# Two-layer trunk: recurrent mixing, attention, memory attention and gated convolutional FFN

A Trainium2 kernel in Tile, and a series of changes to it. Each change is traced through the code, then its result is given.

Activations lie as 128 feature partitions by 512 tokens. Most matmul operands are split into an F32R high part and a low remainder, so that three TensorE products stand for one fp32 product. Python code, with generators interleaved by `weave` outside `ffn`, traces the phases: recurrent pairs through `prepare`, `front` and `back`, then `ffn`, then attention with memory reads, then `ffn` again. In `ffn`, each of 22 hidden tiles goes through `eight`, the direct product, or through `seven`, which forms a 2x2 block product (v and g rows, two K halves, two token halves) from seven block products, accumulated in PSUM tiles `a`, `b` and `c` and finished by `gated`. ScalarE and VectorE split operands and evacuate PSUM, and queues move weights and spilled tiles. Pools hand out slots by tag, and tracked reads and writes of each tile produce the semaphores that order the engines.

## The inputs

The reference program's inputs, by name, type and shape:

~~~text
x: float32 [1, 512, 1024]
mem: float32 [1, 256, 1024]
mem_norm: float32 [1024]
ln1: float32 [2, 1024]
ln2: float32 [2, 1024]
w_out: float32 [2, 1024, 1024]
w_mem_kv: float32 [2, 1024, 512]
ffn_in: float32 [2, 1024, 5632]
ffn_conv: float32 [2, 3, 2816]
ffn_conv_b: float32 [2, 2816]
ffn_out: float32 [2, 2816, 1024]
a_w_in: float32 [1, 1024, 2560]
a_mu_rkv: float32 [1, 3, 768]
a_mu_x: float32 [1, 3, 1024]
a_w0: float32 [1, 768]
a_w1: float32 [1, 1024, 64]
a_w2: float32 [1, 64, 768]
a_a0: float32 [1, 768]
a_a1: float32 [1, 1024, 64]
a_a2: float32 [1, 64, 768]
a_g1: float32 [1, 1024, 128]
a_g2: float32 [1, 128, 768]
a_k_k: float32 [1, 768]
a_k_a: float32 [1, 768]
a_r_k: float32 [1, 12, 64]
a_lnx_w: float32 [1, 768]
a_lnx_b: float32 [1, 768]
a_mu_v: float32 [0, 1024]
a_v0: float32 [0, 768]
a_v1: float32 [0, 1024, 32]
a_v2: float32 [0, 32, 768]
ln_kv: float32 [1024]
w_kv: float32 [1024, 1536]
b_w_in: float32 [1, 1024, 1024]
b_rel: float32 [1, 12, 320]
ln_f: float32 [1024]
~~~

## The kernel

This version passes the check below. Parts that the changes do not touch are left out, as marked.

~~~python
import math
from contextlib import ExitStack
import numpy as np
import concourse.bass as bass
import concourse.tile as tile
from concourse import mybir
from concourse._compat import with_exitstack
F32 = mybir.dt.float32
F32R = mybir.dt.float32r
AF = mybir.ActivationFunctionType
ALU = mybir.AluOpType
AX = mybir.AxisListType
I32 = mybir.dt.int32
PSUM = bass.MemoryType.PSUM
P = 128
S = 512
KD = 8
NPAIR = 6
NFF = 22
NMEM = 256
NCH = 8
RMS_EPS = 1e-6
LN_X_EPS = 64e-5
_VEC = [
# ... lines 25 to 32 left out
VOFF = {}
_o = 0
for _n, _c in _VEC:
    VOFF[_n] = (_o, _c)
    _o += _c
NVEC = _o
_CST = [("ident", 128), ("ones_d", 2), ("blk1", 128), ("blkc", 128), ("hs1", 2), ("hsm", 2),
        ("m1", 128), ("i64", 64), ("x0", 256)]
NCST0 = 130
COFF = {}
_o = 0
for _n, _c in _CST:
    COFF[_n] = (_o, _c)
    _o += _c
NCST = _o
def _constants():
    f = np.float32
    c = np.zeros((P, NCST), f)
    def put(name, a):
        o, n = COFF[name]
        c[:, o:o + n] = a
    i = np.arange(P)
    same = (i[:, None] // 64) == (i[None, :] // 64)
    put("ident", np.eye(P, dtype=f))
    put("ones_d", np.full((P, 2), 1.0 / 1024, f))
    put("blk1", same.astype(f))
    hs = ((i[:, None] // 64) == np.arange(2)[None, :]).astype(f)
    put("hs1", hs)
    put("hsm", hs / f(64))
    put("blkc", np.eye(P, dtype=f) - same.astype(f) / f(64))
    s = (i % 64)[:, None]
    t = np.arange(64)[None, :]
    put("m1", np.concatenate([(s < t), (s <= t)], axis=1).astype(f))
    put("i64", (s == t).astype(f))
    put("x0", (np.arange(32)[None, None, :] == 4 * np.arange(8)[None, :, None] + (i // 32)[:, None, None])
        .astype(f).reshape(P, 256))
    return c
def weave(gens, tc=None):
    live = [[g[0], float(g[1]), 0.0, 0.0, g[2] if len(g) > 2 else 0, None] for g in gens]
    now = 0.0
    while live:
# ... lines 74 to 86 left out
        if callable(y):
            e[5] = y
            continue
        cost, wait = y if isinstance(y, tuple) else (y, 0)
        now += cost
        e[2] += cost
        e[3] = now + wait
@with_exitstack
def trunk_kernel(ctx, tc, A, out):
    nc = tc.nc
    PE, V, SC, GP = nc.tensor, nc.vector, nc.scalar, nc.gpsimd
    cp = ctx.enter_context(tc.tile_pool(name="cp", bufs=1))
    wp = ctx.enter_context(tc.tile_pool(name="wp", bufs=3))
    dp = ctx.enter_context(tc.tile_pool(name="dp", bufs=1, space=bass.MemoryType.DRAM))
    banks = {}
    def open_banks(stack, **n):
        for k, b in n.items():
            banks[k] = stack.enter_context(tc.tile_pool(name="ps" + k, bufs=b, space=PSUM))
    open_banks(ctx, D=2)
    cst = cp.tile([P, NCST0], F32, name="cst")
    cs2 = []
    vec = cp.tile([P, NVEC], F32, name="vec")
    r1h = cp.tile([P, KD, S], F32R, name="r1h")
    r1l = cp.tile([P, KD, S], F32R, name="r1l")
    acc = cp.tile([P, S], F32, name="acc")
    rho = cp.tile([P, S], F32, name="rho")
    rc = cp.tile([P, 4], F32, name="rc")
    def C(name, lo=0, n=None):
        o, w = COFF[name]
        t, o = (cst, o) if o < NCST0 else (cs2[0], o - NCST0)
        return t[:, o + lo:o + lo + (w if n is None else n)]
    def Vc(name, i):
        return vec[:, VOFF[name][0] + i:VOFF[name][0] + i + 1]
    def ps_d(shape=(P, S)):
        return banks["D"].tile(list(shape), F32, name="psd", tag="psd")
    def ps_s(shape=(P, S)):
        return banks["S"].tile(list(shape), F32, name="pss", tag="pss")
    def ps_l(shape=(P, S)):
        return banks["L"].tile(list(shape), F32, name="psl", tag="psl")
    def ps_f(shape=(P, S)):
        return banks["F"].tile(list(shape), F32, name="psf", tag="psf")
    def ups():
        return ps_s((P, 8, 64))
    def open_tmp(stack, n):
        banks["tmp"] = stack.enter_context(tc.tile_pool(name="ep", bufs=n))
    def tmp(dt=F32, shape=(P, S)):
        return banks["tmp"].tile(list(shape), dt, name="tmp", tag="tmp")
    lo_on = [0]
    def split_w(raw, n, src=None):
        hi = wp.tile([P, 1024], F32R, name="whi", tag="whi")
        lo = wp.tile([P, 1024], F32R, name="wlo", tag="wlo")
        SC.copy(hi[:, :n], raw)
        if src is not None:
            SC.activation(lo[:, :n], raw, AF.Copy, scale=-1.0)
            GP.dma_start(lo[:, :n], src, accum_op=ALU.add)
        else:
            V.tensor_tensor(lo[:, :n], raw, hi[:, :n], op=ALU.subtract)
        return hi, lo
    def load_w(src, n=1024):
        raw = wp.tile([P, 1024], F32, name="wraw", tag="wraw", bufs=2)
        nc.sync.dma_start(raw[:, :n], src)
        return split_w(raw[:, :n], n, src if lo_on[0] else None)
    def mm3(ps, wh, wl, ah, al, start, stop):
        PE.matmul(ps, wh, ah, start=start, stop=False)
        PE.matmul(ps, wh, al, start=False, stop=False)
        PE.matmul(ps, wl, ah, start=False, stop=stop)
    K8 = list(range(8))
    def dense(ps, units, act, order=None, start=True, stop=True):
        ks = [(w, j, k) for w, kk in units for j, k in enumerate(kk)]
        if order is not None:
            ks = [next(q for q in ks if q[2] == k) for k in order]
        for n, ((wh, wl), j, k) in enumerate(ks):
            ah, al = act(k)
            PE.matmul(ps, wh[:, j * P:(j + 1) * P], ah, start=start and n == 0, stop=False)
            PE.matmul(ps, wh[:, j * P:(j + 1) * P], al, start=False, stop=False)
            if n % 3 == 2 or n == len(ks) - 1:
                yield 432 * (n % 3 + 1)
        for n, ((wh, wl), j, k) in enumerate(ks):
            PE.matmul(ps, wl[:, j * P:(j + 1) * P], act(k)[0], start=False, stop=stop and n == len(ks) - 1)
            if n % 4 == 3 or n == len(ks) - 1:
                yield 216 * (n % 4 + 1)
    def run(g):
        for y in g:
            assert not callable(y) or y()
    def pair_of(h_, l_):
        return lambda k: (h_[:, k], l_[:, k])
    def split_to(h_, l_, src):
        SC.copy(h_, src)
        V.tensor_tensor(l_, src, h_, op=ALU.subtract)
    def rsqrt_small(pool, a, n):
        r = pool.tile([P, 8], F32, name="rsq", tag="rsq")
        q = pool.tile([P, 8], F32, name="rsq2", tag="rsq2")
        V.tensor_scalar(r[:, :n].bitcast(I32), a.bitcast(I32), -0.5, 1597463007.0, op0=ALU.mult, op1=ALU.add)
        for _ in range(3):
            V.tensor_tensor(q[:, :n], r[:, :n], r[:, :n], op=ALU.mult)
            V.scalar_tensor_tensor(q[:, :n], q[:, :n], -0.5, a, op0=ALU.mult, op1=ALU.mult)
            V.scalar_tensor_tensor(r[:, :n], q[:, :n], 1.5, r[:, :n], op0=ALU.add, op1=ALU.mult)
        return r
    def norm_tile(src, m, gain, h_, l_):
        sq = acc if m == 0 else tmp()
        SC.activation(sq[:], src, AF.Square)
        if m:
            V.tensor_tensor(acc[:], acc[:], sq[:], op=ALU.add)
        if gain is not None:
            scaled_split(src, m, gain, h_, l_)
    def scaled_split(src, m, gain, h_, l_):
        SC.activation(h_[:, m], src, AF.Copy, scale=Vc(gain, m))
        V.scalar_tensor_tensor(l_[:, m], src, Vc(gain, m), h_[:, m], op0=ALU.mult, op1=ALU.subtract)
    def norm_rho(acc_, rho_, n=4, rc_=None):
        run(norm_steps(acc_, rho_, n, rc_))
    def norm_steps(acc_, rho_, n=4, rc_=None):
        ps = ps_s()
        for t in range(n):
            PE.matmul(ps[:, 2 * t:2 * t + 2], acc_[:, t * P:(t + 1) * P], C("ones_d"), start=True, stop=True)
        a = cp.tile([P, 8], F32, name="rha", tag="rha")
        V.tensor_scalar(a[:, :n], ps[:, 0:2 * n:2], RMS_EPS, None, op0=ALU.add)
        r = rsqrt_small(cp, a[:, :n], n)
        if rc_ is not None:
            V.tensor_copy(rc_[:, :n], r[:, :n])
        yield 0
        bc = tmp()
        V.tensor_copy(bc[:, :n * P].rearrange("p (t c) -> p t c", c=P), r[:, :n].unsqueeze(2).to_broadcast([P, n, P]))
        pt = ps_s()
        for t in range(n):
            PE.transpose(pt[:, t * P:(t + 1) * P], bc[:, t * P:(t + 1) * P], C("ident"))
        SC.copy(rho_, pt[:, :n * P])
    def mem_attention(l, score, cost, dst, pr_tile, pt_tile):
        prs, pts = {}, {}
        def rows(f, hh):
            st = cp.tile([P, 16], F32, name="mst", tag="mst", bufs=2)
# ... lines 217 to 261 left out
    def mem_cost(score):
        return 2 * (2 * (2 * score + 2 * 430) + 1720)
    def out_ahead(l, act, order, n, pre):
        for m in range(n):
            w = load_w(A["w_out"][l, m])
            ps = ps_d()
            pre.append((w, ps))
            yield from dense(ps[:], [(w, K8)], act, order=order, stop=False)
    def out_proj(l, act, gain, h_, l_, xT, order, pre=(), done=(), added=0):
        for m in range(KD):
# ... lines 272 to 274 left out
            if m < len(pre):
                w, ps = pre[m]
                run(dense(ps[:], [(w, K8)], act, order=[k for k in order if k not in done], start=False))
            else:
                w = load_w(A["w_out"][l, m])
                ps = ps_d()
                run(dense(ps[:], [(w, K8)], act, order=order))
            V.tensor_tensor(xT[:, m], xT[:, m], ps[:], op=ALU.add)
            norm_tile(xT[:, m], m, gain, h_, l_)
    SEVEN = [j for j in range(4, 18) if j % 3 != 0]
    HT = (slice(0, 256), slice(256, 512))
    def ffn(l, hp, ih, il, h_, l_, xT, after, last=None):
        f3h = hp.tile([P, NFF - 8, S], F32R, name="f3h")
        f3l = hp.tile([P, NFF - 8, S], F32R, name="f3l")
        xd = dp.tile([KD, P, S], F32, name="xd", tag="xd", bufs=2)
        act = pair_of(ih, il)
        def hid(j):
            return (h_[:, j], l_[:, j]) if j < 8 else (f3h[:, j - 8], f3l[:, j - 8])
        def low(k):
            return (f3h, f3l)[k // 2][:, 10 + 2 * (k % 2):12 + 2 * (k % 2)]
        def high(k):
            return xh[0][:, 2 * k:2 * k + 2]
        xh = []
        def B(r, c):
            return lambda k: (ih[:, 4 * r + k, HT[c]], il[:, 4 * r + k, HT[c]])
        def T(n):
            n -= 1
            return lambda k: (high(k)[:, n // 2, HT[n % 2]], low(k)[:, n // 2, HT[n % 2]])
        def sums(k):
            u, w = tmp(), tmp()
            for t_, q in ((u, k), (w, k + 4)):
                nc.sync.dma_start(t_[:], xd[q])
                SC.activation(t_[:], t_[:], AF.Copy, scale=Vc(f"ln2_{l}", q))
            t12, t34 = tmp(), tmp()
            V.tensor_tensor(t12[:, HT[0]], u[:, HT[1]], u[:, HT[0]], op=ALU.subtract)
            V.tensor_tensor(t34[:, HT[0]], w[:, HT[1]], u[:, HT[1]], op=ALU.subtract)
            V.tensor_tensor(t12[:, HT[1]], w[:, HT[1]], t12[:, HT[0]], op=ALU.subtract)
            V.tensor_tensor(t34[:, HT[1]], w[:, HT[0]], t12[:, HT[1]], op=ALU.subtract)
            for n, t_ in enumerate((t12, t34)):
                split_to(high(k)[:, n], low(k)[:, n], t_[:])
        def gated(j, g, v):
            c = tmp()
            SC.activation(c[:], g[:], AF.Identity, scale=Vc(f"cw2_{l}", j), bias=Vc(f"cb_{l}", j))
            V.scalar_tensor_tensor(c[:, 1:S], g[:, 0:S - 1], Vc(f"cw1_{l}", j), c[:, 1:S], op0=ALU.mult, op1=ALU.add)
            V.scalar_tensor_tensor(c[:, 2:S], g[:, 0:S - 2], Vc(f"cw0_{l}", j), c[:, 2:S], op0=ALU.mult, op1=ALU.add)
            SC.activation(c[:], c[:], AF.Gelu)
            V.tensor_tensor(c[:], v, c[:], op=ALU.mult)
            split_to(*hid(j), c[:])
        def eight(j):
            wg = load_w(A["ffn_in"][l, j, 0])
            wv = load_w(A["ffn_in"][l, j, 1])
            pg = ps_f()
            n = 0
# ... lines 328 to 335 left out
            gated(j, g, pv[:])
        def prod(ps, w, o, a, start=True):
            wh, wl = w
            for k in range(4):
                ws = slice(o + k * P, o + k * P + P)
                ah, al = a(k)
                PE.matmul(ps, wh[:, ws], ah, start=start and k == 0, stop=False, skip_group_check=not start)
                PE.matmul(ps, wh[:, ws], al, start=False, stop=False, skip_group_check=not start)
            for k in range(4):
                PE.matmul(ps, wl[:, o + k * P:o + k * P + P], a(k)[0], start=False, stop=k == 3,
                          skip_group_check=not start)
        def own(name, n):
            return tuple(hp.tile([P, n], F32R, name=name + q, tag=name + q) for q in "hl")
        def split2(w, raw):
            split_to(w[0][:], w[1][:], raw)
            return w
        def seven(j):
            rv = wp.tile([P, 1024], F32, name="wraw", tag="wraw", bufs=2)
            rg = hp.tile([P, 1024], F32, name="rg", tag="rg", bufs=2)
            nc.sync.dma_start(rv[:], A["ffn_in"][l, j, 1])
            nc.sync.dma_start(rg[:], A["ffn_in"][l, j, 0])
            one, two = slice(0, 512), slice(512, 1024)
            V.tensor_tensor(rg[:, one], rg[:, one], rg[:, two], op=ALU.add)
            wv = split_w(rv[:], 1024)
            w1 = split2(own("w1", 512), rg[:, one])
            w2 = split2(own("w2", 512), rg[:, two])
            V.tensor_tensor(rg[:, one], rg[:, one], rv[:, one], op=ALU.subtract)
            V.tensor_tensor(rg[:, two], rg[:, two], rg[:, one], op=ALU.subtract)
            V.tensor_tensor(rv[:, two], rv[:, two], rg[:, one], op=ALU.subtract)
            wx = split_w(rg[:], 1024)
            w4 = split2(own("w4", 512), rv[:, two])
            b, c = ps_d((P, 256)), ps_f((P, 256))
            v, g = tmp(), tmp()
            prod(b[:], wv, 0, B(0, 0))
            SC.copy(v[:, HT[0]], b[:])
            yield
            prod(c[:], w1, 0, T(1))
            prod(b[:], wx, 0, T(2), False)
            SC.copy(v[:, HT[1]], b[:])
            a = ps_f((P, 256))
            prod(a[:], wv, 512, B(1, 0))
            V.tensor_tensor(v[:, HT[0]], a[:], v[:, HT[0]], op=ALU.add)
            prod(b[:], wx, 512, T(3), False)
            SC.copy(g[:, HT[1]], b[:])
            V.tensor_tensor(g[:, HT[1]], c[:], g[:, HT[1]], op=ALU.add)
            V.tensor_tensor(g[:, HT[1]], g[:, HT[1]], rho[:, HT[1]], op=ALU.mult)
            yield
            prod(b[:], w2, 0, T(4), False)
            V.tensor_tensor(g[:, HT[0]], b[:], rho[:, HT[0]], op=ALU.mult)
            prod(c[:], w4, 0, B(1, 1), False)
            V.tensor_tensor(v[:, HT[1]], c[:], v[:, HT[1]], op=ALU.add)
            gated(j, g, v[:])
        for m in range(KD):
            GP.dma_start(xd[m], xT[:, m])
        xh.append(mid.tile([P, KD, S], F32R, name="xh", tag="xT"))
        rest = None
        for j in range(NFF):
            t = (seven if j in SEVEN else eight)(j)
            next(t)
            if rest is not None:
                run(rest)
                rest = None
# ... lines 398 to 405 left out
            if j == SEVEN[-1] + 1:
                xT = mid.tile([P, KD, S], F32, name="xT", tag="xT")
# ... lines 408 to 424 left out
    HS = (top, bot)
    mid = ctx.enter_context(tc.tile_pool(name="mid", bufs=1))
    xT = mid.tile([P, KD, S], F32, name="xT", tag="xT")
# ... lines 428 to 433 left out
    lp = actx.enter_context(tc.tile_pool(name="lp", bufs=1))
    cs2.append(lp.tile([P, NCST - NCST0], F32, name="cs2"))
    kmT0 = lp.tile([P, 2, NMEM], F32, name="kmT0")
    vm0 = lp.tile([P, 2, 256], F32, name="vm0")
    vm = {0: vm0}
    kv1 = dp.tile([2, P, 2, 256], F32, name="kv1", tag="kv1")
    gsh = lp.tile([P, S], F32R, name="gsh")
    gsl = lp.tile([P, S], F32R, name="gsl")
    zw = lp.tile([P, S], F32R, name="zw")
    E = lp.tile([P, NCH, 65], F32, name="E")
    Tts = [lp.tile([P, NCH, 64], F32, name=f"Tt{n_}") for n_ in range(3)]
    om = lp.tile([P, 18], F32, name="om")
    blk1 = lp.tile([P, P], F32R, name="blk1")
    zs = lp.tile([P, S], F32R, name="zs")
    kneg = lp.tile([P, 6], F32, name="kneg")
    oka, kah = (lp.tile([P, 6], F32, name=n_) for n_ in ("oka", "kah"))
    aw0h = lp.tile([P, 12], F32, name="aw0h")
    kp = actx.enter_context(tc.tile_pool(name="kp", bufs=1))
    def kt_(name, shape=(P, S), bufs=None, dt=F32):
        if bufs is None:
            return kp.tile(list(shape), dt, name=name, tag=name)
        return kp.tile(list(shape), dt, name=name, tag=name, bufs=bufs)
    def flat(t, n):
        return t[:].rearrange("p a b c -> p (a b c)").rearrange("p (m s) -> p m s", m=n)
    def bc8(ap):
        return ap.unsqueeze(1).to_broadcast([P, 8, 64])
    def lora_load(idx):
        raw = wp.tile([P, 1024], F32, name="wraw", tag="wraw", bufs=2)
        nc.sync.dma_start(raw[:], A["lora"][idx])
        return raw
# ... lines 464 to 476 left out
    for u in range(2):
        nc.sync.dma_start(memT[u], A["memT"][:, 4 * u:4 * u + 4])
    GP.memset(acc[:, 0:1], 0.0)
    SC.activation(acc[:, 0:1], acc[:, 0:1], AF.Tanh)
    GP.memset(E[:, :, 0:1], 1.0)
    for t_ in Tts:
        for h in range(2):
            GP.memset(t_[h * 64 + 32:h * 64 + 64, :, 0:32], 0.0)
    hact = pair_of(r1h, r1l)
    mh, ml = (flat(kt_("ML", (P, 2, NCH, 192), bufs=2), 12)[:, 0:8].bitcast(F32R) for _ in range(2))
    macc = kt_("W", (P, 8, 64))[:].rearrange("p c t -> p (c t)")
    mrc = lp.tile([P, 4], F32, name="mrc")
    def lora_split(idx, raw):
        w = split_w(raw[:], 1024)
        mraw = xT[:, 3 * idx:3 * idx + 2].rearrange("p m s -> p (m s)")
        r3 = raw[:].rearrange("p (k f) -> p k f", k=8)
        m3 = mraw.rearrange("p (k f) -> p k f", k=8)
        for nm, lo, hi_ in ([("mux_w", 0, 64), ("mux_a", 64, 128)] if idx == 0 else [("mux_g", 0, 128)]):
            o, n = VOFF[nm]
            V.tensor_tensor(m3[:, :, lo:hi_], r3[:, :, lo:hi_],
                            vec[:, o:o + 8].unsqueeze(2).to_broadcast([P, 8, hi_ - lo]), op=ALU.mult)
        return w, split_w(mraw, 1024)
    for m in range(KD):
        scaled_split(xs[m // 2][:, m % 2], m, "ln1_0", r1h, r1l)
        if m == 1:
            lw = lora_split(0, lraw[0])
    for m in range(KD):
        sq = acc if m == 0 else tmp()
        SC.activation(sq[:], xs[m // 2][:, m % 2], AF.Square)
        if m:
            V.tensor_tensor(acc[:], acc[:], sq[:], op=ALU.add)
    norm_rho(acc, rho[:])
    GP.memset(acc[:], 1.0)
    GP.memset(acc[:, 0:S:64], 0.0)
    V.tensor_copy(blk1[:], C("blk1"))
    o_ = VOFF["mu_r"][0]
    V.tensor_scalar(om[:], vec[:, o_:o_ + 18], -1.0, 1.0, op0=ALU.mult, op1=ALU.add)
    o_ = VOFF["k_k"][0]
    V.tensor_scalar(kneg[:], vec[:, o_:o_ + 6], -1.0, None, op0=ALU.mult)
    o_ = VOFF["k_a"][0]
    V.tensor_scalar(oka[:], vec[:, o_:o_ + 6], -0.5, 1.0, op0=ALU.mult, op1=ALU.add)
    V.tensor_scalar(kah[:], vec[:, o_:o_ + 6], 0.5, None, op0=ALU.mult)
    o_ = VOFF["a0"][0]
    V.tensor_scalar(aw0h[:], vec[:, o_:o_ + 12], 0.5, None, op0=ALU.mult)
    def lora_pair(idx, w, wm):
        pa, pb = ps_l(), ps_l()
        yield from dense(pa[:], [(w, K8)], hact)
        yield from dense(pb[:], [(wm, K8)], hact)
        b_ = tmp()
        V.tensor_tensor(b_[:], pb[:], rho[:], op=ALU.mult)
        z = tmp()
        V.tensor_tensor(z[:], pa[:], rho[:], op=ALU.mult)
        V.tensor_tensor(z[:], z[:], b_[:], op=ALU.subtract)
        V.tensor_tensor(z[:, 1:S], z[:, 1:S], b_[:, 0:S - 1], op=ALU.add)
        if idx == 0:
            SC.activation(z[0:64, :], z[0:64, :], AF.Tanh)
            SC.copy(zw[0:64, :], z[0:64, :])
            SC.copy(zs[64:128, :], z[64:128, :])
            V.tensor_tensor(zw[64:128, :], z[0:64, :], zw[0:64, :], op=ALU.subtract)
            V.tensor_tensor(zs[0:64, :], z[64:128, :], zs[64:128, :], op=ALU.subtract)
        else:
            SC.activation(z[:], z[:], AF.Tanh, scale=0.5)
            V.tensor_scalar(z[:], z[:], 0.5, 0.5, op0=ALU.mult, op1=ALU.add)
            split_to(gsh[:], gsl[:], z[:])
    def mem_kv():
        norm = norm_steps(macc[:, :NMEM], macc[:, NMEM:], 2, mrc)
        yield next(norm)
        for l in range(2):
# ... lines 545 to 552 left out
            for u in range(2):
                wh, wl = load_w(A["w_memv"][l, u])
                for j in range(4):
                    k = u * 4 + j
                    for t in range(2):
# ... lines 558 to 561 left out
                        PE.matmul(pt, ml[:, k, ts], wh[:, ws], start=False, stop=False)
                        PE.matmul(pt, mh[:, k, ts], wl[:, ws], start=False, stop=k == 7)
                    yield 650
            for t in range(2):
                SC.activation(vm_[:, t], ps[t][:, :256], AF.Copy, scale=mrc[:, t:t + 1])
            if l:
                nc.sync.dma_start(kv1[0], km)
                nc.sync.dma_start(kv1[1], vm_)
    MEMKV_COST = 2 * (16 * 648 + 8 * 650) + 600
    def c3(ap):
        return ap.rearrange("p (c t) -> p c t", c=NCH)
    I64 = COFF["i64"][0] - NCST0
    def head_rsqrt(sq, sel, fix, bank):
        ps = bank()
        for t in range(4):
            PE.matmul(ps[:, 2 * t:2 * t + 2], sq[:, t * P:(t + 1) * P], C(sel), start=True, stop=True)
        a = kt_("hra", (P, 8), bufs=2)
        fix(a[:], ps[:, 0:8])
        r = rsqrt_small(kp, a[:], 8)
        yield 700, 3000
        bc = tmp()
        V.tensor_copy(bc[:].rearrange("p (g c) -> p g c", c=64), r[:].unsqueeze(2).to_broadcast([P, 8, 64]))
        pt = bank()
        for t in range(4):
            PE.transpose(pt[:, t * P:(t + 1) * P], bc[:, t * P:(t + 1) * P], C("ident"))
        yield pt
    U = [(c, h, HS[h], HS[1 - h]) for c in range(NCH) for h in range(2)]
    MC = 16 * 80
    def prepare(i, T):
        if i > 1:
            lo_on[0] = 1
        T["w"] = load_w(A["wA"][i * 3 + 1])
        wa = kt_("wa", (P, 2, P))
        for h in range(2):
            nc.sync.dma_start(wa[HS[h]], A["wa2"][i].rearrange("p (a f) -> p a f", a=2))
        wah = kt_("wah", (P, 2, P), dt=F32R)
        wal = kt_("wal", (P, 2, P), dt=F32R)
        split_to(wah[:], wal[:], wa[:])
        pz = ps_s()
        pa = ps_s()
# ... lines 602 to 627 left out
        KB = KBs[i % 2]
        AR = kt_("AR", (P, NCH, 2, 64), bufs=2)
# ... lines 630 to 633 left out
        def decay():
            cum = tmp()
            V.tensor_tensor_scan(cum[:], acc[:], sig[:], 0.0, op0=ALU.mult, op1=ALU.add)
            SC.activation(E[:, :, 1:65], c3(cum[:]), AF.Exp, scale=-math.exp(-0.5))
            SC.copy(dE[:], E[:, :, 64])
            SC.activation(Ei[:], cum[:], AF.Exp, scale=math.exp(-0.5))
            yield 0
        def keys():
            k = T["k"]
            SC.activation(kn[:], k, AF.Copy, scale=kneg[:, i:i + 1])
            sq = tmp()
            SC.activation(sq[:], kn[:], AF.Square)
            hr = head_rsqrt(sq, "hs1", lambda o, p: V.tensor_scalar(o, p, 1e-24, None, op0=ALU.max), ps_s)
            yield next(hr)
            pr_ = next(hr)
            V.tensor_tensor(kn[:], kn[:], pr_[:], op=ALU.mult)
            V.tensor_tensor(AR[:, :, 0, :], c3(kn[:]), E[:, :, 0:64], op=ALU.mult)
            b = tmp()
            V.scalar_tensor_tensor(b[:], th[:], 1.0, kn[:], op0=ALU.add, op1=ALU.mult)
            V.scalar_tensor_tensor(KB[:, :, 1, :], c3(b[:]), -0.5, c3(Ei[:]), op0=ALU.mult, op1=ALU.mult)
            f = tmp()
            SC.activation(f[:], th[:], AF.Identity, scale=kah[:, i:i + 1], bias=oka[:, i:i + 1])
            V.tensor_tensor(kh[:], k, f[:], op=ALU.mult)
            V.tensor_tensor(KB[:, :, 0, :], c3(kh[:]), c3(Ei[:]), op=ALU.mult)
            yield 430
            psl = ups()
            for c, h, ap, vp in U:
                PE.matmul(psl[ap, c], AR[ap, c, 0], KB[ap, c, 1], start=True, stop=True)
            Lc = kt_("Lc", (P, NCH, 32))
            d1 = dp.tile([4, NCH, 32, 32], F32, name="d1", tag="d1", bufs=2)
            for u in range(4):
                rw = slice(u * 32, u * 32 + 32)
                SC.copy(Lc[rw], psl[rw, :, u % 2 * 32:u % 2 * 32 + 32])
                nc.sync.dma_start(d1[u].rearrange("c i s -> i c s"), Lc[rw])
            SC.copy(KB[:, :, 2, :], KB[:, :, 0, :])
            Lr = kt_("Lr", (P, 32, 32))
            for g in range(4):
                nc.sync.dma_start(Lr[g * 32:g * 32 + 32], d1[:].rearrange("u c i s -> (u c) i s"))
            X = kt_("Xs", (P, 8, 32))
            V.tensor_copy(X[:].rearrange("p m i -> p (m i)"), C("x0"))
            for q in range(31):
# ... lines 675 to 678 left out
                        V.scalar_tensor_tensor(X[:, m, q + 1:], L1[:, :, 0], X[:, m, q:q + 1], X[:, m, q + 1:],
                                               op0=ALU.mult, op1=ALU.add)
                    continue
                u = kt_("Xu", (P, 80))
                uv = u[:, 0:k * n].rearrange("p (m i) -> p m i", i=n)
                V.tensor_tensor(uv, L1.rearrange("p i o -> p o i").to_broadcast([P, k, n]),
                                X[:, 0:k, q:q + 1].to_broadcast([P, k, n]), op=ALU.mult)
                V.tensor_tensor(X[:, 0:k, q + 1:], X[:, 0:k, q + 1:], uv, op=ALU.add)
            d2 = dp.tile([4, NCH, 8, 4, 32], F32, name="d2", tag="d2", bufs=2)
            for g in range(4):
                nc.sync.dma_start(d2[:, :, :, g, :].rearrange("u c m i -> (u c) m i"), X[g * 32:g * 32 + 32])
            for u in range(4):
                rw = slice(u * 32, u * 32 + 32)
                nc.sync.dma_start(Tt[rw, :, u % 2 * 32:u % 2 * 32 + 32], d2[u].rearrange("c m g i -> (m g) c i"))
            yield MC
        def bonus():
# ... lines 695 to 718 left out
    PREP_COST = 24 * 648 + 860 + 700 + 430 + MC + 430
    def front(i, T):
        v, KB, AR, Tt = c3(T["v"]), T["KB"], T["AR"], T["Tt"]
        ML = kt_("ML", (P, 2, NCH, 192), bufs=2)
# ... lines 723 to 735 left out
        VT = kt_("VT", (P, 3, NCH, 64), bufs=2)
# ... lines 737 to 758 left out
    FRONT_COST = 2 * 1000 + 1000 + 800
    def own_tiles():
        return (kt_("W", (P, 8, 64)), kt_("MQ", (P, 8, 128)), kt_("X", (P, 8, 32)), kt_("Tl", (P, NCH, 32)),
                kt_("g2h", (P, P), dt=F32R), kt_("g2l", (P, P), dt=F32R), ps_l)
    def other_tiles():
        ar = kt_("AR", (P, NCH, 2, 64), bufs=2)[:].rearrange("p c s t -> p (c s t)")
        part = lambda o, n: ar[:, o:o + 8 * n].rearrange("p (c t) -> p c t", c=8)
        mq = kt_("Lr", (P, 32, 32))[:].rearrange("p a b -> p (a b)").rearrange("p (c t) -> p c t", c=8)
        g = kt_("Xs", (P, 2, P), dt=F32R)
        return part(0, 64), mq, part(512, 32), part(768, 32), g[:, 0], g[:, 1], ps_d
    def back(i, T, dst, tiles=own_tiles, go=None):
        Rq, dE, bon, ML, VT, Tt = (T[n] for n in ("Rq", "dE", "bon", "ML", "VT", "Tt"))
        W, MQ, X5, Tl, g2h, g2l, bank = tiles()
        g2 = tmp(F32, (P, P)) if go is not None else kt_("g2", (P, P))
        nc.sync.dma_start(g2, A["g2"][i])
        split_to(g2h[:], g2l[:], g2[:])
        for lo in (slice(0, 32), slice(64, 96)):
            V.transpose(Tl[lo], Tt[lo, :, 0:32])
        ps = ups()
        for c, h, ap, vp in U:
            lo, hi_ = slice(h * 64, h * 64 + 32), slice(h * 64 + 32, h * 64 + 64)
            PE.matmul(ps[hi_, c, 0:32], ML[lo, h, c, 32:64], Tl[lo, c], start=True, stop=True,
                      tile_position=(h * 64, h * 64 + 32))
        for h in range(2):
            hi_ = slice(h * 64 + 32, h * 64 + 64)
            SC.copy(X5[hi_], ps[hi_, :, 0:32])
        yield 650
# ... lines 786 to 830 left out
        for c in range(8):
# ... lines 832 to 836 left out
            if c:
                for h in range(2):
                    PE.matmul(psy[HS[h], c], St[HS[h], c], MQ[HS[h], c, 0:64], start=False, stop=c == 7)
                yield 150, (600 if c < 7 else 0)
        yc = tmp()
        SC.copy(yc[:], psy[:].rearrange("p c t -> p (c t)"))
        T["state"] = True
        sq = tmp()
        SC.activation(sq[:], yc[:], AF.Square)
        yield 0, 1700
        hr = head_rsqrt(sq, "hsm", lambda o, p: V.tensor_scalar(o, p, LN_X_EPS, None, op0=ALU.add), ps_s)
        yield next(hr)
        pr_ = next(hr)
        if go is not None:
            yield go
        pg = ps_s() if i == NPAIR - 1 else ps_l()
        mm3(pg[:], g2h[:], g2l[:], gsh[:], gsl[:], True, True)
        V.tensor_tensor(yc[:], yc[:], pr_[:], op=ALU.mult)
        V.scalar_tensor_tensor(yc[:], yc[:], Vc("lnx_w", i), bon[:], op0=ALU.mult, op1=ALU.add)
        dst(i, yc, pg)
        yield 1080
    BACK_COST = 2 * 650 + 2 * MC + 4 * 1100 + 1700 + 6 * 150 + 7 * 150 + 700 + 1080
    mixd = dp.tile([4, P, S], F32, name="mixd", tag="mixd")
    def dst_mix(i, yc, pg):
        V.scalar_tensor_tensor(yc[:], yc[:], Vc("lnx_b", i), pg[:], op0=ALU.add, op1=ALU.mult)
        if i < 4:
            nc.sync.dma_start(mixd[i], yc[:])
        else:
            split_to(r1h[:, i], r1l[:, i], yc[:])
    def q_mem(src, act, qm):
        for f in range(2):
            w = load_w(src(f))
            ps = ps_d()
            yield from dense(ps[:], [(w, K8)], act)
            V.scalar_tensor_tensor(qm[f], ps[:], 0.125, rho[:], op0=ALU.mult, op1=ALU.mult)
    def dst_mem(f, pso):
        SC.copy(r1h[:, 6 + f], pso[:])
        V.tensor_tensor(r1l[:, 6 + f], pso[:], r1h[:, 6 + f], op=ALU.subtract)
    def flush_mix():
        for m in range(4):
            t_ = tmp()
            nc.sync.dma_start(t_[:], mixd[m])
            split_to(r1h[:, m], r1l[:, m], t_[:])
            yield 1
    def chain(*gs_):
        for g in gs_:
            yield from g
    def lora_one():
        yield from lora_pair(1, *lora_split(1, lraw[1]))
# ... lines 886 to 910 left out
    def score_a(ps, f, hh, qc):
        PE.matmul(ps, qmA[f][HS[hh], qc], kmT0[HS[hh], f], start=True, stop=True)
# ... lines 913 to 915 left out
    def told(g, n):
        yield from g
        over.add(n)
    AHEAD = [0, 1, 2, 3, 6, 7, 4]
    NA = 4
# ... lines 921 to 938 left out
    def later(ns):
        yield 0, ns
# ... lines 941 to 952 left out
    mid2 = ctx.enter_context(tc.tile_pool(name="mid2", bufs=1))
    r2h = mid2.tile([P, KD, S], F32R, name="r2h")
    r2l = mid2.tile([P, KD, S], F32R, name="r2l")
# ... lines 956 to 961 left out
    with fctx:
        hp = fctx.enter_context(tc.tile_pool(name="hpA", bufs=1))
        xT = ffn(0, hp, r2h, r2l, r1h, r1l, xT, lambda xT, m: norm_tile(xT[:, m], m, "ln1_1", r2h, r2l))
        norm_rho(acc, rho[:], 4, rc)
    with ExitStack() as bctx:
        open_banks(bctx, S=6)
        open_tmp(bctx, 4)
        bp = bctx.enter_context(tc.tile_pool(name="bp", bufs=1))
        ap_ = bctx.enter_context(tc.tile_pool(name="ap", bufs=2))
        mixb = dp.tile([KD, P, S], F32, name="mixb", tag="mixb")
        kmT1, vm1 = (bp.tile([P, 2, 256], F32, name=n_) for n_ in ("kmT1", "vm1"))
# ... lines 973 to 975 left out
        def put_aside(m, src):
            t_ = tmp()
            SC.copy(t_[:], src)
            nc.sync.dma_start(mixb[m], t_[:])
        def take_back(*ms):
            for m in ms:
                yield lambda: (m if m < 4 else f"m{m - 6}") in done
                t_ = tmp()
                nc.sync.dma_start(t_[:], mixb[m])
                split_to(r2h[:, m], r2l[:, m], t_[:])
                yield 1
# ... lines 987 to 989 left out
        LAG = 3
        UNITS = [0, 1, "m0", "m1", 2, 3, 4, 5]
        def after_unit(i, n):
            at = UNITS.index(i) - n
            return lambda: at < 0 or UNITS[at] in done
        def q_proj(i, T, unit=None):
# ... lines 996 to 1001 left out
            qs = ap_.tile([P, 2, S], F32R, name="qs", tag="qs", bufs=3)
# ... lines 1003 to 1006 left out
        def k_proj(i, T):
# ... lines 1008 to 1013 left out
            ks = ap_.tile([P, 2, S], F32R, name="ks", tag="ks")
            kl = ap_.tile([P, 2, S], F32R, name="kl", tag="kl")
# ... lines 1016 to 1022 left out
        def v_proj(g):
            yield lambda: g < 2 or 2 * g - 3 in done
            vS[g] = ap_.tile([P, 4, 256], F32, name="vS", tag="vS")
# ... lines 1026 to 1039 left out
        def attention(i, T):
            yield lambda: "k" in T and i // 2 in vS
            qs, (ks, kl) = T["q"], T["k"]
            big = [ap_.tile([P, S], F32, name="big", tag="big", bufs=3) for hh in range(2)]
# ... lines 1044 to 1046 left out
            pts = [ap_.tile([P, 4, S], F32, name="ptT", tag="ptT", bufs=3) for hh in range(2)]
            sbs = {}
            def rows(hh, qt):
                n = (qt + 1) * P
                st = ap_.tile([P, 4], F32, name="st", tag="st", bufs=6)
# ... lines 1052 to 1056 left out
                sb = sbs[hh, qt] = ap_.tile([P, S], F32, name="sb", tag="sb", bufs=4)
# ... lines 1058 to 1062 left out
            def turn(hh, qt):
                n = (qt + 1) * P
                pst_ = ps_s()
                for kt in range(qt + 1):
                    PE.transpose(pst_[:, kt * P:(kt + 1) * P], sbs[hh, qt][:, kt * P:(kt + 1) * P], C("ident"))
                yield n * 0.85
                SC.copy(pts[hh][:, 0:qt + 1, qt * P:(qt + 1) * P], pst_[:, :n].rearrange("p (a b) -> p a b", b=P))
# ... lines 1070 to 1088 left out
        ATT_COST = 2 * 1280 * 1.7 + 2300
# ... lines 1090 to 1093 left out
        def pt_tile(f, hh, kt):
            if f not in ptB:
                ptB[f] = ap_.tile([P, 4, S], F32, name="ptT", tag="ptT", bufs=3)
            return ptB[f][:, hh * 2 + kt]
        Tm = [{}, {}]
        def mem_qk(f):
            yield from q_proj(6 + f, Tm[f], f"m{f}")
            yield after_unit(f"m{f}", 2)
            ks = ap_.tile([P, 2, S], F32R, name="ks", tag="ks")
            kl = ap_.tile([P, 2, S], F32R, name="kl", tag="kl")
# ... lines 1104 to 1109 left out
        def score_b(ps, f, hh, qc):
            ks, kl = Tm[f]["k"]
            PE.matmul(ps, Tm[f]["q"][:, hh, qc], ks[:, hh, :NMEM], start=True, stop=False)
            PE.matmul(ps, Tm[f]["q"][:, hh, qc], kl[:, hh, :NMEM], start=False, stop=True)
        def dst_memb(f, pso):
            put_aside(6 + f, pso[:])
            done.add(f"m{f}")
        def wait_for(c):
            yield c
        memB = mem_attention(1, score_b, 430, dst_memb,
                             lambda hh, q2: ap_.tile([P, S], F32, name="sb", tag="sb", bufs=4), pt_tile)
        pre = []
        att = [attention(i, Tb[i]) for i in range(NPAIR)]
        weave([(chain(*att[:2], wait_for(lambda: "k" in Tm[1]), memB, *att[2:]), NPAIR * ATT_COST + mem_cost(430)),
               (chain(*qk(1), mem_qk(0), mem_qk(1), v_proj(1), *qk(2), *qk(3), v_proj(2), q_proj(4, Tb[4]),
                      q_proj(5, Tb[5]), k_proj(4, Tb[4]), take_back(0, 1, 2, 6, 7), k_proj(5, Tb[5]), take_back(3),
                      out_ahead(1, act2, [0, 1, 2, 6, 7, 3], 2, pre)),
                1.05 * (6 * 16 * 648 + 2 * 32 * 324 + 12 * 648))])
    with ExitStack() as fctx:
        open_banks(fctx, S=2, F=4)
        open_tmp(fctx, 6)
        hp = fctx.enter_context(tc.tile_pool(name="hpB", bufs=1))
        out_proj(1, act2, "ln2_1", r1h, r1l, xT, [0, 1, 2, 6, 7, 3, 4, 5], pre, [0, 1, 2, 6, 7, 3])
        norm_rho(acc, rho[:])
        def after(xT, m):
            norm_tile(xT[:, m], m, None, None, None)
            SC.activation(xT[:, m], xT[:, m], AF.Copy, scale=Vc("ln_f", m))
        def finish(us, hid, xT):
            m = KD - 1
            hts = (slice(0, 256), slice(256, 512))
            def half(u):
                ps = pss[u] = ps_d((P, 256))
                yield from dense(ps[:], us, lambda k: tuple(t[:, hts[u]] for t in hid(k)))
            def store(u):
# ... lines 1144 to 1155 left out
                for g in range(0, KD, 4):
                    o = wp.tile([P, 1024], F32, name="wraw", tag="wraw", bufs=2)
# ... lines 1158 to 1166 left out
def _wtile(w, nf=P):
    nk = w.shape[0] // P
    nm = w.shape[1] // nf
    return np.ascontiguousarray(w.reshape(nk, P, nm, nf).transpose(2, 1, 0, 3).reshape(nm, P, nk * nf))
def _vtile(w):
    n = w.shape[1] // 256
    return np.ascontiguousarray(w.reshape(2, 4, P, n, 256).transpose(3, 0, 2, 1, 4).reshape(n, 2, P, 1024))
def _cols(v):
    return v.reshape(-1, P).T
def layout(i):
    g = {k: np.asarray(v) for k, v in i.items()}
    A = {}
    A["xT"] = np.ascontiguousarray(g["x"][0].T.reshape(KD, P, S).transpose(1, 0, 2))
    A["memT"] = np.ascontiguousarray(g["mem"][0].T.reshape(KD, P, NMEM).transpose(1, 0, 2))
    v = {"mem_norm": g["mem_norm"], "ln_kv": g["ln_kv"], "ln_f": g["ln_f"],
         "mu_r": g["a_mu_rkv"][0, 0], "mu_k": g["a_mu_rkv"][0, 1], "mu_v": g["a_mu_rkv"][0, 2],
         "mux_w": g["a_mu_x"][0, 0], "mux_a": g["a_mu_x"][0, 1], "mux_g": g["a_mu_x"][0, 2],
         "a0": g["a_a0"][0], "w0": g["a_w0"][0], "k_k": g["a_k_k"][0], "k_a": g["a_k_a"][0], "r_k": g["a_r_k"][0].reshape(-1),
         "lnx_w": g["a_lnx_w"][0], "lnx_b": g["a_lnx_b"][0]}
    for l in range(2):
        v[f"ln1_{l}"] = g["ln1"][l]
        v[f"ln2_{l}"] = g["ln2"][l]
        for j in range(3):
            v[f"cw{j}_{l}"] = g["ffn_conv"][l, j]
        v[f"cb_{l}"] = g["ffn_conv_b"][l]
    A["vec"] = np.ascontiguousarray(np.concatenate([_cols(v[n]) for n, _ in _VEC], axis=1))
    A["cst"] = _constants()
    wa = _wtile(g["a_w_in"][0])
    order = [x for p in range(6) for x in (p, 6 + p, 12 + p)] + [18, 19]
    A["wA"] = np.ascontiguousarray(wa[order])
    lo = np.concatenate([g["a_w1"][0], g["a_a1"][0], g["a_g1"][0]], axis=1)
    A["lora"] = _wtile(lo)
    pair = lambda w: np.ascontiguousarray(w.reshape(-1, 6, P).transpose(1, 0, 2))
    A["wa2"] = np.concatenate([pair(g["a_w2"][0]), pair(g["a_a2"][0])], axis=2)
    A["g2"] = pair(g["a_g2"][0])
    A["w_memk"] = np.stack([_wtile(g["w_mem_kv"][l][:, :256]) for l in range(2)])
    A["w_memv"] = np.stack([_vtile(g["w_mem_kv"][l][:, 256:])[0] for l in range(2)])
    A["w_out"] = np.stack([_wtile(g["w_out"][l]) for l in range(2)])
    fi = []
    for l in range(2):
        t = _wtile(g["ffn_in"][l])
        fi.append(np.stack([t[:NFF], t[NFF:]], axis=1))
    A["ffn_in"] = np.stack(fi)
    A["ffn_out"] = np.stack([_wtile(g["ffn_out"][l]) for l in range(2)])
    A["w_kvk"] = _wtile(g["w_kv"][:, :768])
    A["w_kvv"] = _vtile(g["w_kv"][:, 768:])
    A["wB"] = _wtile(g["b_w_in"][0])
    idx = np.clip(np.arange(P)[:, None] + 384 - np.arange(S)[None, :], -63, 256) + 63
    A["rel"] = np.ascontiguousarray(g["b_rel"][0][:, idx].reshape(6, 2, P, S).transpose(0, 2, 1, 3))
    return A
def kernel(**inputs):
    import concourse.bacc as _bacc
    import concourse.tile as _tile
    from concourse import mybir as _mybir
    from concourse.bass_utils import run_bass_kernel_spmd as _run
    A = layout(inputs)
    nc = _bacc.Bacc("TRN2", target_bir_lowering=False, num_devices=1)
    arrays, aps = {}, {}
    for name, a in A.items():
        arrays[f"in_{name}_dram"] = a
        aps[name] = nc.dram_tensor(f"in_{name}_dram", a.shape, _mybir.dt.from_np(a.dtype), kind="ExternalInput").ap()
    out = nc.dram_tensor("out_0_dram", (P, KD, S), F32, kind="ExternalOutput").ap()
# ... lines 1229 to 1231 left out
    got = r.results[0]["out_0_dram"]
    return np.ascontiguousarray(got.transpose(2, 1, 0).reshape(1, S, KD * P))
~~~

## The check

Each version is built for the chip and then run in the instruction-level simulator with its race detector on. The run must end, and the outputs must be finite and agree with the reference within bounds. A version can fail by a data race (a PSUM bank conflict among them), a semaphore race, a deadlock, NaN or inf, wrong values, a read of memory that it has not written, or a refusal by the build. The simulator fills memory that was never written with NaN and refuses most reads of bytes that still belong to an earlier tile. Tile gives a tile its slot at its first write; tiles of one tag take their slots in the order in which the code first writes them, while other ready work may be reordered; a deadlock over slots is found when the kernel is built.

## Change 1, to the kernel above

~~~diff
--- before.py
+++ after.py
@@ -290,8 +290,9 @@
         act = pair_of(ih, il)
         def hid(j):
             return (h_[:, j], l_[:, j]) if j < 8 else (f3h[:, j - 8], f3l[:, j - 8])
-        def low(k):
-            return (f3h, f3l)[k // 2][:, 10 + 2 * (k % 2):12 + 2 * (k % 2)]
+        tl = hp.tile([P, 6, S], F32R, name="tl")
+        def low(k, n):
+            return tl[:, 2 * k + n] if k < 3 else (f3h, f3l)[n][:, NFF - 9]
         def high(k):
             return xh[0][:, 2 * k:2 * k + 2]
         xh = []
@@ -299,7 +300,7 @@
             return lambda k: (ih[:, 4 * r + k, HT[c]], il[:, 4 * r + k, HT[c]])
         def T(n):
             n -= 1
-            return lambda k: (high(k)[:, n // 2, HT[n % 2]], low(k)[:, n // 2, HT[n % 2]])
+            return lambda k: (high(k)[:, n // 2, HT[n % 2]], low(k, n // 2)[:, HT[n % 2]])
         def sums(k):
             u, w = tmp(), tmp()
             for t_, q in ((u, k), (w, k + 4)):
@@ -311,7 +312,7 @@
             V.tensor_tensor(t12[:, HT[1]], w[:, HT[1]], t12[:, HT[0]], op=ALU.subtract)
             V.tensor_tensor(t34[:, HT[1]], w[:, HT[0]], t12[:, HT[1]], op=ALU.subtract)
             for n, t_ in enumerate((t12, t34)):
-                split_to(high(k)[:, n], low(k)[:, n], t_[:])
+                split_to(high(k)[:, n], low(k, n), t_[:])
         def gated(j, g, v):
             c = tmp()
             SC.activation(c[:], g[:], AF.Identity, scale=Vc(f"cw2_{l}", j), bias=Vc(f"cb_{l}", j))
@@ -352,37 +353,36 @@
         def seven(j):
             rv = wp.tile([P, 1024], F32, name="wraw", tag="wraw", bufs=2)
             rg = hp.tile([P, 1024], F32, name="rg", tag="rg", bufs=2)
+            one, two = slice(0, 512), slice(512, 1024)
+            nc.sync.dma_start(rg[:], A["ffn_in"][l, j, 0])
+            GP.dma_start(rg[:, one], A["ffn_in"][l, j, 0][:, two], accum_op=ALU.add)
             nc.sync.dma_start(rv[:], A["ffn_in"][l, j, 1])
-            nc.sync.dma_start(rg[:], A["ffn_in"][l, j, 0])
-            one, two = slice(0, 512), slice(512, 1024)
-            V.tensor_tensor(rg[:, one], rg[:, one], rg[:, two], op=ALU.add)
             wv = split_w(rv[:], 1024)
             w1 = split2(own("w1", 512), rg[:, one])
-            w2 = split2(own("w2", 512), rg[:, two])
             V.tensor_tensor(rg[:, one], rg[:, one], rv[:, one], op=ALU.subtract)
-            V.tensor_tensor(rg[:, two], rg[:, two], rg[:, one], op=ALU.subtract)
+            wy = split_w(rg[:], 1024)
+            V.tensor_tensor(rv[:, one], rg[:, two], rg[:, one], op=ALU.subtract)
             V.tensor_tensor(rv[:, two], rv[:, two], rg[:, one], op=ALU.subtract)
-            wx = split_w(rg[:], 1024)
-            w4 = split2(own("w4", 512), rv[:, two])
+            wx = split2(own("wx", 1024), rv[:])
             b, c = ps_d((P, 256)), ps_f((P, 256))
             v, g = tmp(), tmp()
             prod(b[:], wv, 0, B(0, 0))
             SC.copy(v[:, HT[0]], b[:])
             yield
             prod(c[:], w1, 0, T(1))
-            prod(b[:], wx, 0, T(2), False)
+            prod(b[:], wy, 0, T(2), False)
             SC.copy(v[:, HT[1]], b[:])
             a = ps_f((P, 256))
             prod(a[:], wv, 512, B(1, 0))
             V.tensor_tensor(v[:, HT[0]], a[:], v[:, HT[0]], op=ALU.add)
-            prod(b[:], wx, 512, T(3), False)
+            prod(b[:], wx, 0, T(3), False)
             SC.copy(g[:, HT[1]], b[:])
             V.tensor_tensor(g[:, HT[1]], c[:], g[:, HT[1]], op=ALU.add)
             V.tensor_tensor(g[:, HT[1]], g[:, HT[1]], rho[:, HT[1]], op=ALU.mult)
             yield
-            prod(b[:], w2, 0, T(4), False)
+            prod(b[:], wy, 512, T(4), False)
             V.tensor_tensor(g[:, HT[0]], b[:], rho[:, HT[0]], op=ALU.mult)
-            prod(c[:], w4, 0, B(1, 1), False)
+            prod(c[:], wx, 512, B(1, 1), False)
             V.tensor_tensor(v[:, HT[1]], c[:], v[:, HT[1]], op=ALU.add)
             gated(j, g, v[:])
         for m in range(KD):
@@ -1220,7 +1220,7 @@
     from concourse import mybir as _mybir
     from concourse.bass_utils import run_bass_kernel_spmd as _run
     A = layout(inputs)
-    nc = _bacc.Bacc("TRN2", target_bir_lowering=False, num_devices=1)
+    nc = _bacc.Bacc("TRN2", target_bir_lowering=False, num_devices=1, dynamic_dma_scratch_size=4096)
     arrays, aps = {}, {}
     for name, a in A.items():
         arrays[f"in_{name}_dram"] = a
~~~

The change moves the low halves of the FFN's operand sums into a new tile `tl` and the last slot of `f3h` and `f3l`, forms one weight sum by accumulating DMA, regroups the weight splits, and sets a DMA scratch size. Two things are to be checked: whether each `prod` in `seven` pairs its operand with the matching half of `wx` or `wy`, and whether `hid(21)` is written only after `low(3, n)` is last read.

`rv` holds the v weights of the two K halves, A11 and A12; `rg` holds A21 and A22. The accumulating DMA writes `rg[:, one]` behind the load that wrote the same bytes, a tracked dependency, and leaves S1 = A21 + A22. Subtracting `rv[:, one]` gives S2 = S1 - A11, so `wy` is [S2, A22]. `rv`, already split into `wv`, becomes [A22 - S2, A12 - S2] and is split into `wx`; A22 - S2 equals A11 - A21. `sums` gives T1 = B12 - B11, T2 = B22 - T1, T3 = B22 - B12, T4 = B21 - T2. The products S1·T1, S2·T2, (A11 - A21)·T3, A22·T4, (A12 - S2)·B22, A11·B11 and A12·B21 are Winograd's seven.

`low(3, n)` is slot `NFF - 9` = 13, which `hid(j)` reaches only at j = 21. `SEVEN` ends at 17, and `run(rest)` drains a carried generator in the next iteration. Every read of `low` is therefore traced by j = 18, and the write at j = 21 waits for those reads.

Verdict: it passes the check.

Result: the version passed the check.

## Change 2, on top of change 1

~~~diff
--- before.py
+++ after.py
@@ -281,7 +281,7 @@
                 run(dense(ps[:], [(w, K8)], act, order=order))
             V.tensor_tensor(xT[:, m], xT[:, m], ps[:], op=ALU.add)
             norm_tile(xT[:, m], m, gain, h_, l_)
-    SEVEN = [j for j in range(4, 18) if j % 3 != 0]
+    SEVEN = [j for j in range(4, 21) if j % 5 != 3]
     HT = (slice(0, 256), slice(256, 512))
     def ffn(l, hp, ih, il, h_, l_, xT, after, last=None):
         f3h = hp.tile([P, NFF - 8, S], F32R, name="f3h")
@@ -375,7 +375,7 @@
             a = ps_f((P, 256))
             prod(a[:], wv, 512, B(1, 0))
             V.tensor_tensor(v[:, HT[0]], a[:], v[:, HT[0]], op=ALU.add)
-            prod(b[:], wx, 0, T(3), False)
+            prod(b[:], wx, 512, T(3), False)
             SC.copy(g[:, HT[1]], b[:])
             V.tensor_tensor(g[:, HT[1]], c[:], g[:, HT[1]], op=ALU.add)
             V.tensor_tensor(g[:, HT[1]], g[:, HT[1]], rho[:, HT[1]], op=ALU.mult)
~~~

The change enlarges `SEVEN` to the indices from 4 to 20 with `j % 5 != 3`, and takes the weights for `T(3)` from offset 512 of `wx`. Two things are to be checked: whether `low(3, n)` in `f3h` and `f3l` stays intact until `seven(20)` has read it, and whether the half of `wx` at offset 512 holds the weight combination that `T(3)` requires.

From j = 8 on, `hid(j)` uses slot `j - 8` of `f3h` and `f3l`, so among the hidden tiles only `hid(21)` is written to slot 13, where `low(3, n)` lies. The new `SEVEN` ends at 20, so 21 takes `eight`, whose closing statement is `gated(j, g, pv[:])`. `next(t)` stops at a yield ahead of it and `run(rest)` comes next, so `seven(20)` has read the slot first. This place holds.

Call the halves of `rv` A11 and A12 and those of the loaded `rg` A21 and A22. With S2 = A21 + A22 - A11 in `rg[:, one]`, `rv[:, one]` becomes A22 - S2 = A11 - A21 and `rv[:, two]` becomes A12 - S2. `wx` is split from `rv`, so offset 512 holds A12 - S2, the weights for `B(1, 1)`.

`T(3)` is B22 - B12 and requires A11 - A21. The product instead adds a surplus (A12 - A22)·(B22 - B12) to `b`. `g[:, HT[1]]` copies that sum, and `g[:, HT[0]]` takes it after `T(4)`, so `gated` receives wrong gates in 14 of 22 hidden tiles.

Verdict: it gives wrong values.

Result: the version gave wrong values.

~~~text
output 0 (1, 512, 1024): relative error 7.805e-01 (under 2e-2 is asked for); farthest at (0, 158, 830): 22.170698165893555 for -22.09527015686035
~~~

## Change 3, on top of change 1

~~~diff
--- before.py
+++ after.py
@@ -281,7 +281,7 @@
                 run(dense(ps[:], [(w, K8)], act, order=order))
             V.tensor_tensor(xT[:, m], xT[:, m], ps[:], op=ALU.add)
             norm_tile(xT[:, m], m, gain, h_, l_)
-    SEVEN = [j for j in range(4, 18) if j % 3 != 0]
+    SEVEN = [j for j in range(4, 21) if j % 5 != 3]
     HT = (slice(0, 256), slice(256, 512))
     def ffn(l, hp, ih, il, h_, l_, xT, after, last=None):
         f3h = hp.tile([P, NFF - 8, S], F32R, name="f3h")
~~~

The change enlarges `SEVEN` so that more FFN indices, up to 20, take the seven-product path. Two things are to be checked: whether the operands `low(3, n)` in the last slot of `f3h` and `f3l` are read by `seven(20)` before `hid(21)` overwrites them, and whether `xh` is last read before `xT` takes its slot at `SEVEN[-1] + 1`.

`low(3, n)` is `(f3h, f3l)[n][:, NFF - 9]`, slot 13, and `hid(j)` uses slot `j - 8`. Among the hidden tiles only `hid(21)` is written to slot 13; `hid(19)` and `hid(20)` land in slots 11 and 12. The new `SEVEN` is 4 to 7, 9 to 12, 14 to 17, 19 and 20, so 21 takes `eight`. The write of `hid(21)` comes from `gated(j, g, pv[:])`, the closing statement of `eight`. `next(t)` stops at a yield ahead of that statement, and `run(rest)` follows `next(t)`. Whatever remains of `seven(20)` is thus traced before the write, and its recorded reads hold the write back.

`xh` is a tile of `mid` with tag `xT`, and `mid` has `bufs=1`. `SEVEN[-1] + 1` is now 21, and the `mid.tile` call stands after `run(rest)` in that iteration. The slot is released once all accessors of `xh` are done, and those are traced by then, because `T` is called only in `seven` and no index above 20 takes it. The new `xT` gets the slot behind the last read.

Verdict: it passes the check.

Result: the version passed the check.

## Change 4, on top of change 3

~~~diff
--- before.py
+++ after.py
@@ -370,7 +370,7 @@
             SC.copy(v[:, HT[0]], b[:])
             yield
             prod(c[:], w1, 0, T(1))
-            prod(b[:], wy, 0, T(2), False)
+            prod(b[:], wx, 0, T(2), False)
             SC.copy(v[:, HT[1]], b[:])
             a = ps_f((P, 256))
             prod(a[:], wv, 512, B(1, 0))
~~~

The change makes the product with `T(2)` in `seven` take its weights from the first half of `wx` in place of the first half of `wy`. Two things are to be checked: whether that half of `wx` holds the weight combination that `T(2)` requires, and whether the partial sum left in `b` is the one that both `v[:, HT[1]]` and the later products into `b` need.

Call the halves of `rv` A11 and A12 and those of the loaded `rg` A21 and A22. After the accumulating DMA and the subtraction, `rg[:, one]` is S2 = A21 + A22 - A11, and `wy` is split from `rg` as [S2, A22]. `rv[:, one]` is then set to A22 - S2, which is A11 - A21, and `wx` is split from `rv`. `T(2)` is B22 - T1 with T1 = B12 - B11, and the seven-product form multiplies it by S2. The first half of `wx` holds A11 - A21, the weights for `T(3)`, so the weights do not match.

`b` starts as A11·B11 from `prod(b[:], wv, 0, B(0, 0))`, and the `T(2)` product accumulates into it. It should reach A11·B11 + S2·T2; it carries a surplus (2·A11 - 2·A21 - A22)·T2 instead. `v[:, HT[1]]` copies it at once. The `T(3)` and `T(4)` products add onto the same `b`, so `g[:, HT[1]]` and `g[:, HT[0]]` inherit it, and nothing added from `c` cancels it. Only `v[:, HT[0]]`, copied earlier, is right, in 14 of 22 hidden tiles.

Verdict: it gives wrong values.

Result: the version gave wrong values.

~~~text
output 0 (1, 512, 1024): relative error 1.291e+00 (under 2e-2 is asked for); farthest at (0, 365, 434): 32.25104904174805 for -20.604106903076172
~~~
